# A change to a kernel

A Trainium2 kernel in raw Bass. Each change is traced through the code before it is run; then its result is given, and at the end why.

## The inputs

From the reference program:

~~~python
D_MODEL = 1024
BATCH = 1
SEQ = 1024
DEPTH = 1
CHUNK = 64
Q_BLOCK = 128
PLE_DIM = 256
D_FF = 4 * D_MODEL
EPS = 1e-6
GLA_HEADS = 4
GLA_DK = D_MODEL // 16
GLA_DV = D_MODEL // 8
GLA_GATE_RANK = 16
GLA_TAU = 16.0
GLA_WIDTH = GLA_HEADS * GLA_DV
MLA_HEADS = 8
MLA_NOPE = 64
MLA_ROPE = 32
MLA_V = 64
MLA_QK = MLA_NOPE + MLA_ROPE
MLA_Q_RANK = 256
MLA_KV_RANK = 128
MLA_WIDTH = MLA_HEADS * MLA_V
ROPE_THETA = 10000.0
D_MIX = GLA_WIDTH + MLA_WIDTH
IN_SPLITS = (GLA_HEADS * GLA_DK, GLA_HEADS * GLA_DK, GLA_WIDTH, GLA_GATE_RANK,
             GLA_WIDTH, MLA_Q_RANK, MLA_KV_RANK, MLA_ROPE)
D_IN = (GLA_HEADS * GLA_DK * 2 + GLA_WIDTH * 2 + GLA_GATE_RANK
        + MLA_Q_RANK + MLA_KV_RANK + MLA_ROPE)
CTX_LEN = 256
GRID_W = 64
N_MIXERS = 3
N_ATTN = (DEPTH + 2) // N_MIXERS
N_FNET = (DEPTH + 1) // N_MIXERS
N_RWKV = DEPTH // N_MIXERS
NORM_EPS = 1e-6
DA_HEADS = 8
DA_HEAD_DIM = D_MODEL // DA_HEADS // 2
ROPE_BASE = 10000.0
SUBLN_EPS = 1e-5
FN_GROUPS = 8
def setup_inputs(seed=0):
    out = dict(first_inputs(seed))
    for name, value in second_inputs(seed + 1).items():
        if name != "x":
            out[name + "_2"] = value
    return out
def setup_inputs(seed=0):
    import zlib
    import numpy as np
    out = dict(_drawn_inputs(seed))
    spreads = {}
    factors = {'gla_gate_b': 3.049,
     'mla_q_norm': 7.237,
     'mla_kv_norm': 3.843,
     'qk_norm_q': 6.832,
     'qk_norm_k': 6.745,
     'ple_norm': 4.795,
     'b_ple_gate': 4.874,
     'ctx_2': 8.0,
     'c_ctx_2': 7.507,
     'norm_gain_2': 8.0,
     'ada_b_2': 8.0,
     'final_gain_2': 7.722,
     'da_lam_q_2': 8.0,
     'da_lam_k_2': 8.0,
     'da_subln_gain_2': 22.15}
    for name, (base, spread) in spreads.items():
        noise = np.random.default_rng([zlib.crc32(name.encode()), seed]).standard_normal(out[name].shape)
        drawn = base * np.exp(spread * noise) if base else spread * noise
        out[name] = jnp.asarray(drawn.astype(out[name].dtype))
    for name, factor in factors.items():
        out[name] = (out[name] * factor).astype(out[name].dtype)
    return out
~~~

## The kernel

This version passes the check below. Parts that the changes do not touch are left out, as marked.

~~~python
from contextlib import ExitStack
import concourse.bass as bass
from concourse import mybir
F32 = mybir.dt.float32
F32R = mybir.dt.float32r
I32 = mybir.dt.int32
ALU = mybir.AluOpType
ACT = mybir.ActivationFunctionType
AX = mybir.AxisListType
P = 128
S = 1024
D = 1024
TT = S // P
KT = D // P
NCOL = 512
HALVES = S // NCOL
# ... lines 17 to 20 left out
MH, MNOPE, MROPE, MV, MQK = 8, 64, 32, 64, 96
MQR, MKVR = 256, 128
DH, DD = 8, 64
D_FF = 4096
LAMBDA_INIT = 0.2
SLOTS = 4
# ... lines 27 to 32 left out
        half, i = divmod(k, KT // 2)
        return self.halves[half][rows, i, cols]
class Chip:
    def __init__(self, nc, ctx):
        self.nc, self.ctx = nc, ctx
        self.used = []
        self.Xhi, self.Xlo = Tiles(), Tiles()
        self.out_stored = nc.alloc_semaphore("out_stored")
    def sb(self, name, shape, dt=F32, ctx=None, side=None):
        return (ctx or self.ctx).enter_context(self.nc.sbuf_tensor(name, shape, dt, side=side))
    def hold_x(self, name, ctx, halves=(0, 1)):
# ... lines 44 to 79 left out
    def load_head(self, sp, d, h, z, signal):
        q, k_hi, k_lo = (self.da[x][h % 2] for x in ("q", "k_hi", "k_lo"))
        hi, lo = d["dk_hi"][h, z], d["dk_lo"][h, z]
# ... lines 83 to 89 left out
    def banks(self, name, ctx, n=8):
        return [ctx.enter_context(self.nc.psum_tensor(f"{name}{i}", [P, NCOL], F32)) for i in range(n)]
    def sem(self, name, ctx):
        s = self.nc.alloc_semaphore(name)
        self.used.append(s)
        return s
# ... lines 96 to 129 left out
    def __init__(self, chip, name, ctx, groups, done=None):
# ... lines 131 to 133 left out
        self.hi = c.sb(f"{name}_w_hi", [P, 2, KT, NCOL], F32R, ctx=ctx)
        self.lo = c.sb(f"{name}_w_lo", [P, 2, KT, NCOL], F32R, ctx=ctx)
# ... lines 136 to 141 left out
        self.first = [sum(len(x) for x in groups[:g]) for g in range(len(groups) + 1)]
# ... lines 143 to 149 left out
        at = 0
# ... lines 151 to 181 left out
def product(nc, out, terms, cols, last_inc=None, ready=None):
    n = 0
    total = 3 * len(terms)
    for t, ((ah, al), (bh, bl)) in enumerate(terms):
        if ready:
            ready(t)
        for x, y in ((ah, bh), (ah, bl), (al, bh)):
            last = nc.tensor.matmul(out, x, y, start=(n == 0), stop=(n == total - 1))
            n += 1
    if last_inc is not None:
        last.then_inc(last_inc, 1)
    return last
# ... lines 194 to 201 left out
        sb = lambda n, s, dt=F32: c.sb("gf_" + n, s, dt, ctx=ctx, side="right")
        sem = lambda n: c.sem("gf_" + n, ctx)
# ... lines 204 to 226 left out
    def difference(self, slot, block_len, ref, sign=1):
# ... lines 228 to 317 left out
def project_and_prepare(nc, chip, a, d, first):
    c = chip
    GW = 256
# ... lines 321 to 330 left out
    FEATURE = (1, 2)
# ... lines 332 to 347 left out
    with ExitStack() as ctx:
        sb = lambda n, s, dt=F32: c.sb("pp_" + n, s, dt, ctx=ctx)
        sem = lambda n: c.sem("pp_" + n, ctx)
        free = c.H[:].rearrange("p a n -> p (a n)")
        zc = free[:, 0:TT * ZW].rearrange("p (t n) -> p t n", t=TT)
        at = TT * ZW
# ... lines 354 to 386 left out
        w_hi, w_lo = sb("w_hi", [P, KT, 2 * GW], F32R), sb("w_lo", [P, KT, 2 * GW], F32R)
# ... lines 388 to 396 left out
        w_hi_ready, w_lo_ready = sem("w_hi_ready"), sem("w_lo_ready")
# ... lines 398 to 414 left out
        tok_of = lambda t: slice(t * P, (t + 1) * P)
# ... lines 416 to 434 left out
        def result(n):
            g, o = outs[n]
            bank = p_bank[n % 2]
# ... lines 438 to 596 left out
        def _(act):
# ... lines 598 to 610 left out
            def take(n):
# ... lines 612 to 622 left out
                bank, held, _ = result(n)
# ... lines 624 to 910 left out
        def _(pe):
            def project(s):
# ... lines 913 to 915 left out
                bank = p_bank[n % 2][:, 0:NCOL if g in FEATURE else width(g)]
# ... lines 917 to 1009 left out
def gated_linear_attention(nc, chip, a, d, first):
    c = chip
    CH = 4
    UT = first.UT
    UNITS = [(h, p) for h in range(TT // CH) for p in range(GH // 2)]
    LEVELS, TAU, NQ = first.LEVELS, first.TAU, first.NQ
    CHUNKS = len(UNITS) * CH
    MOD_AT = 2
    BLOCKS = ([(0, 0, P, 0, P)] + [(1, at, 64, 0, 64) for at in range(0, P, 64)] +
              [(NQ - 1, at, 32, 0, 32) for at in range(0, P, 32)] + [(2, at, 16, 16, 16) for at in range(0, P, 32)])
    with ExitStack() as ctx:
        sb = lambda n, s, dt=F32: c.sb("gla_" + n, s, dt, ctx=ctx)
        sem = lambda n: c.sem("gla_" + n, ctx)
# ... lines 1023 to 1040 left out
        on = sb("on", [P, 2, CH, 2 * GDV])
# ... lines 1042 to 1058 left out
        scored, st_ready, st_used = sem("scored"), sem("st_ready"), sem("st_used")
# ... lines 1060 to 1072 left out
        def out_bank(u, half):
# ... lines 1074 to 1354 left out
        def _(pe):
# ... lines 1356 to 1363 left out
            def scores(n):
# ... lines 1365 to 1375 left out
                for lv, at, n_s, ahead, n_t in BLOCKS:
                    at_s, at_t = i * P + at, i * P + at + ahead
                    for hd in range(2):
# ... lines 1379 to 1382 left out
                        if (lv, at, n_s, ahead, n_t) == BLOCKS[-1]:
                            last.then_inc(scored, 1)
# ... lines 1385 to 1456 left out
def latent_attention(nc, chip, a, d):
# ... lines 1458 to 1460 left out
    PER = QT // 2
    U = MH * PER
    G = U // 2
    KB = QT + 1
    CHUNKS = 3
    BUF = 4
    W = 2 * P
    STEPS = range(-3, U + 3)
# ... lines 1469 to 1484 left out
                    out.append((slice(base + skip, base + W), j, place + j, skip, low, j == 0 and not low))
        return out
# ... lines 1487 to 1492 stand in the diff
        prob = sb("prob", [P, BUF, KB * P])
        pT_hi, pT_lo = sb("pT_hi", [P, 2, KB + 1, W], F32R), sb("pT_lo", [P, 2, KB + 1, W], F32R)
        o_low, o_sum = sb("o_low", [MV, NCOL]), sb("o_sum", [P, NCOL])
        low_score, sums, inv = (sb(x, [P, U, 2]) for x in ("low_score", "sums", "inv"))
# ... lines 1497 to 1502 left out
        mask_ready, mask_copied, scored, low_score_ready, exp_ready = (
            sem(x) for x in ("mask_ready", "mask_copied", "scored", "low_score_ready", "exp_ready"))
        inv_ready, prob_ready, turned, hi_ready, lo_ready = (
            sem(x) for x in ("inv_ready", "prob_ready", "turned", "hi_ready", "lo_ready"))
# ... lines 1507 to 1515 stand in the diff
            return slice(MV * (h % 2), MV * (h % 2) + MV)
# ... lines 1517 to 1520 left out
        def _(sp):
            for h in range(MH):
                if h >= 2:
                    sp.wait_ge(scored, 2 * PER * (h - 1))
# ... lines 1525 to 1528 left out
                for place, src in ((v[:, h % 2, :, 0], d["mv_hi"][h].rearrange("t p v -> p t v")),
                                   (v[:, h % 2, :, 1], d["mv_lo"][h].rearrange("t p v -> p t v"))):
# ... lines 1531 to 1536 stand in the diff
            sp.wait_ge(x_loaded, 16)
        @block.gpsimd
        def _(pool):
# ... lines 1540 to 1544 left out
            def normalize(u):
                pool.wait_ge(inv_ready, u + 1)
                if u >= 7 and u % 2:
                    pool.wait_ge(o_lo, (u - 5) // 2)
# ... lines 1549 to 1552 left out
            def low_out(g):
                x = rows_of(g)
                pool.wait_ge(o_hi, g + 1)
                pool.wait_ge(prob_ready, min(2 * g + 7, U))
                nc.gpsimd.tensor_tensor(place_of(c.Xlo, g), o_sum[x].rearrange("p (a n) -> p a n", n=W),
                                        place_of(c.Xhi, g).bitcast(F32), ALU.subtract).then_inc(o_lo, 1)
            for n in STEPS:
# ... lines 1560 to 1566 stand in the diff
            def score(u, z):
                h = u // PER
# ... lines 1569 to 1591 left out
                last.then_inc(scored, 1)
# ... lines 1593 to 1603 left out
            def values(n):
# ... lines 1605 to 1607 left out
                if half == 0:
                    pe.wait_ge(lo_ready, CHUNKS * n)
# ... lines 1610 to 1639 left out
        def _(act):
# ... lines 1641 to 1646 left out
            def exp(u, z):
                _, blocks, first = parts(u)[z]
                act.wait_ge(low_score_ready, 2 * u + z + 1)
                if u >= BUF:
                    act.wait_ge(turned, CHUNKS * (u - BUF + 1))
# ... lines 1652 to 1654 left out
            def high(u, i):
# ... lines 1656 to 1660 left out
                nc.scalar.activation(pT_hi[:, u // 2 % 2, place:place + blocks, b * P:(b + 1) * P],
                                     turn_bank[m % 2][:, 0:blocks * P].rearrange("p (j q) -> p j q", q=P), ACT.Copy)\
                    .then_inc(hi_ready, 1)
            def copy_low(g):
# ... lines 1665 to 1667 left out
                nc.scalar.activation(o_low[:], o_bank[MV:2 * MV, :], ACT.Copy).then_inc(o_low_ready, 1)
            def high_out(g):
                act.wait_ge(o_sum_ready, g + 1)
                nc.scalar.activation(place_of(c.Xhi, g), o_sum[rows_of(g)].rearrange("p (a n) -> p a n", n=W), ACT.Copy)\
                    .then_inc(o_hi, 1)
            for n in STEPS:
                if 0 <= n < U:
                    high(n, 0)
                    high(n, 1)
                if 0 <= n + 2 < U:
# ... lines 1678 to 1681 left out
                    high_out((n - 4) // 2)
                if 0 <= n < U:
# ... lines 1684 to 1689 stand in the diff
                blocks = parts(u)[z][1]
                dve.wait_ge(scored, 2 * u + z + 1)
# ... lines 1692 to 1696 left out
            def low(u, i):
                m = CHUNKS * u + i
# ... lines 1699 to 1701 left out
                nc.vector.tensor_tensor(pT_lo[where],
                                        turn_bank[m % 2][:, 0:blocks * P].rearrange("p (j q) -> p j q", q=P),
                                        pT_hi[where].bitcast(F32), ALU.subtract).then_inc(lo_ready, 1)
            def add(g):
                dve.wait_ge(o_low_ready, g + 1)
                if g:
                    dve.wait_ge(o_lo, g)
# ... lines 1709 to 1727 left out
class UpPlan:
    BLOCKS, WHOLE = D_FF // (2 * P), 2
# ... lines 1730 to 1740 left out
        self.first = [sum(sizes[:b]) for b in range(self.BLOCKS + 1)]
# ... lines 1742 to 1746 left out
    def slot(self, b, kj):
# ... lines 1748 to 1767 left out
    def stored_before(self, b, i):
        slot = self.stores(b)[i][3]
        return self.stored_upto(b - 1, slot) + sum(x[3] == slot for x in self.stores(b)[:i])
def residual_to_differential(nc, chip, a, d):
    c = chip
    G = D_FF // NCOL
# ... lines 1774 to 1777 left out
    w_out, w_up, w_down = a["w_out"][0], a["w_mlp_up"][0], a["w_mlp_down"][0]
    w_gate, w_proj = a["w_ple_gate"][0], a["w_ple_proj"][0]
    MLP_AT = HALVES * KT
    GATE_AT = MLP_AT
    PROJ_AT = GATE_AT + KT
    GATE2_AT = PROJ_AT + PK
    PROJ2_AT = GATE2_AT + KT
    DP_AT = PROJ2_AT + PK
# ... lines 1786 to 1789 left out
    DPG = len(GROUPS)
    CHUNKS = DP_AT + DPG * KT
# ... lines 1792 to 1802 left out
    first_of = [sum(x[0] < p for x in outs) for p in range(DPG)]
# ... lines 1804 to 1810 left out
    dp_chunk = lambda p, k: DP_AT + KT * p + k
    up = UpPlan()
    BLOCKS, WHOLE, UNITS, OPERANDS = up.BLOCKS, up.WHOLE, up.units, up.operands
    RAW = 2 * FT * HALVES
    RAWS = G * RAW
# ... lines 1816 to 1822 left out
        half, y = divmod(x, 2 * FT)
        which, j = divmod(y, FT)
        return g, which, j, half
    gate_chunk = lambda half, k: (GATE2_AT if half else GATE_AT) + k
    proj_chunk = lambda half, k: (PROJ2_AT if half else PROJ_AT) + k
    with ExitStack() as ctx:
        sb = lambda n, s, dt=F32: c.sb("rm_" + n, s, dt, ctx=ctx)
        sem = lambda n: c.sem("rm_" + n, ctx)
        with ExitStack() as early:
            h_hi, h_lo = (c.sb(f"rm_h_{x}", [P, FT, S], F32R, ctx=early) for x in ("hi", "lo"))
# ... lines 1833 to 1837 left out
        ctx_hi, ctx_lo = (c.sb(f"ctx_{x}", [P, KT, CTX], F32R, ctx=ctx) for x in ("hi", "lo"))
        dsb = lambda n, s, dt=F32: c.sb("dp_" + n, s, dt, ctx=ctx)
        out_hi = dsb("out_hi", [P, 2, NCOL])
# ... lines 1841 to 1844 left out
        w_hi, w_lo = sb("w_hi", [P, 2, KT, NCOL], F32R), sb("w_lo", [P, 2, KT, NCOL], F32R)
# ... lines 1846 to 1850 left out
        out_lo = act_r
# ... lines 1852 to 1861 left out
        out_bank = down_bank[0:3]
        turn_bank = (down_bank[3:5], up_bank[1:3], up_bank[1:3])
        dp_bank = (up_bank[0], down_bank[4], down_bank[1], down_bank[0], down_bank[3], down_bank[2])
        gate_bank = (down_bank[3], down_bank[4], down_bank[0])
# ... lines 1866 to 1868 left out
        w_hi_ready, w_lo_ready = sem("w_hi_ready"), sem("w_lo_ready")
        out_ready, out_added = sem("out_ready"), sem("out_added")
# ... lines 1871 to 1875 left out
            sem(x) for x in ("up_hi_ready", "up_lo_ready", "sum_ready", "unit_done", "first_copied", "post_done"))
        rectified, whole_ready, mixed_ready, mixed_hi_ready, mixed_lo_ready = (
# ... lines 1878 to 1885 stand in the diff
        gate_ready, proj_ready, logit_ready, sig_ready, mul_ready, ple_added, full_ready = (
            sem(x) for x in ("gate_ready", "proj_ready", "logit_ready", "sig_ready", "mul_ready", "ple_added", "full_ready"))
# ... lines 1888 to 1896 left out
        def rows(n):
            if n < MLP_AT:
                half, k = divmod(n, KT)
                return w_out[k * P:(k + 1) * P, half * NCOL:(half + 1) * NCOL]
# ... lines 1901 to 1922 left out
        tok_of = lambda t: slice(t * P, (t + 1) * P)
# ... lines 1924 to 1960 left out
        def raw_part(q, part):
            g, which, j, half = raw_of(q)
            if which == 0:
                return (w_hi, w_lo)[part][:, g % 2, HALVES * j + half]
            return inner_place(g, part)[:, j, cols_of(half)]
        def turned_place(i, t, part, k):
            if t >= TT:
                return (ctx_hi, ctx_lo)[part][:, k, tok_of(t - TT)]
            return (c.Xhi, c.Xlo)[part][:, k, tok_of(t)]
# ... lines 1970 to 1979 left out
            order = "p (x b a q) -> p b x a q" if in_order else "p (x a b q) -> p b x a q"
            return t.rearrange(order, a=2, b=2, q=16)[:, b]
# ... lines 1982 to 1996 stand in the diff
                sp.dma_start(place, w_up[kj * NCOL:(kj + 1) * NCOL, b * 2 * P:(b + 1) * 2 * P]
                             .rearrange("(k p) n -> p k n", p=P)).then_inc(up_loaded[up.slot(b, kj)], 16)
            def store_inner(b):
                for f, h, step, slot in up.stores(b):
                    sp.wait_ge(post_done, step)
                    sp.dma_start(d["inner"][2 * b + f][:, cols_of(h)], squares[slot]).then_inc(inner_stored[slot], 16)
            def load_raw(q):
# ... lines 2004 to 2009 left out
                if which and j == 0:
                    for slot in range(4):
# ... lines 2012 to 2020 stand in the diff
                load_pair(1, kj)
            for b in range(BLOCKS):
                if b + 2 < BLOCKS:
                    for kj in range(2):
                        load_pair(b + 2, kj)
                if b == BLOCKS - 1:
# ... lines 2027 to 2029 left out
            for q in range(8, RAWS):
                load_raw(q)
            for n in range(GATE_AT, GATE_AT + SLOTS):
                sp.wait_ge(up_lo_ready, OPERANDS + RAWS - 8 + n % SLOTS + 1)
                load(n)
            for n in range(GATE_AT + SLOTS, PROJ_AT + SLOTS):
# ... lines 2036 to 2077 left out
            for n in range(N):
                p = outs[n][0]
                m = dp_chunk(p + 1, n - first_of[p] + 2)
                if n - first_of[p] < KT and m < CHUNKS:
# ... lines 2082 to 2091 left out
                    swap(n)
                if n >= 1:
# ... lines 2094 to 2100 stand in the diff
                    if n == done_at[-2] + 1 + z:
                        c.load_head(sp, d, 0, z, c.z_loaded[z])
# ... lines 2103 to 2105 left out
        c.dp_stored = [(stored[i], 16 * sum(1 + has_low[m] for m in range(i, N, 2))) for i in range(2)]
        @block.gpsimd
# ... lines 2108 to 2114 stand in the diff
                                                       pair_member(hi, b, True).bitcast(F32), ALU.subtract)
                    last.then_inc(w_lo_ready, 1)
                    return
                nc.gpsimd.tensor_tensor(lo, stage[:, n % SLOTS], hi.bitcast(F32), ALU.subtract).then_inc(w_lo_ready, 1)
            def token_rstd(i, t):
                pool.wait_ge(squared[i], t + 1)
                nc.gpsimd.tensor_scalar(mean[:, i, t:t + 1], sum_at(t), 1.0 / D, EPS, ALU.mult, ALU.add)\
                    .then_inc(mean_ready[i], 1)
# ... lines 2123 to 2129 stand in the diff
                hi, lo = operand_parts(m)
                nc.gpsimd.tensor_tensor(by_k(lo), operand_source(m), by_k(hi).bitcast(F32), ALU.subtract)\
                    .then_inc(up_lo_ready, 1)
            def raw_low(q):
                pool.wait_ge(up_hi_ready, OPERANDS + q + 1)
                nc.gpsimd.tensor_tensor(raw_part(q, 1), raw_tile(q), raw_part(q, 0).bitcast(F32), ALU.subtract)\
# ... lines 2136 to 2141 left out
            for q in range(RAWS):
                raw_low(q)
            for n in range(GATE_AT, PROJ_AT):
# ... lines 2145 to 2149 left out
            def shifted_low(t):
                for b in range(2):
                    pool.wait_ge(full_ready, 2 * t + b + 1)
                    hi, lo = ((ctx_hi, ctx_lo) if t >= TT else (c.Xhi.halves[b], c.Xlo.halves[b]))
                    ks = slice(4 * b, 4 * b + 4) if t >= TT else slice(0, 4)
                    tok = tok_of(t - TT if t >= TT else t)
                    nc.gpsimd.tensor_tensor(lo[:, ks, tok], full[b].rearrange("p (k n) -> p k n", n=P),
                                            hi[:, ks, tok].bitcast(F32), ALU.subtract).then_inc(x_lo_ready[2], 1)
# ... lines 2158 to 2180 left out
        def _(act):
            def split(n):
                act.wait_ge(loaded[n % SLOTS], 16 * loads_of(n))
                hi, _ = parts(n)
                p = (n - DP_AT) // KT
                if p in (0, 1):
                    act.wait_ge(gate_ready, TT * (p + 1))
                elif p >= 2:
                    act.wait_ge(result_ready, done_at[p - 2])
                if p >= 0 and sorted_columns(p):
# ... lines 2191 to 2193 left out
                    last.then_inc(w_hi_ready, 1)
                    return
                nc.scalar.activation(hi, stage[:, n % SLOTS], ACT.Copy).then_inc(w_hi_ready, 1)
# ... lines 2197 to 2213 left out
            def operand_high(m):
# ... lines 2215 to 2217 left out
                if b < WHOLE:
                    act.wait_ge(up_loaded[up.slot(b, i % 2)], 16 * (b // 2 + 1))
                else:
                    kind, x = up.LEFT[i]
                    if kind == "raw":
                        act.wait_ge(up_loaded[up.slot(b, x[0])], 16 * (b // 2 + 1))
                    else:
                        act.wait_ge(sum_ready, 4 * (b - WHOLE) + x + 1)
                nc.scalar.activation(by_k(operand_parts(m)[0]), operand_source(m), ACT.Copy).then_inc(up_hi_ready, 1)
            def mixed_high(k, i):
                act.wait_ge(mixed_ready, 4 * k + (0, 2, 1, 3).index(i) + 1)
                nc.scalar.activation(mixed(i, 0, k), term[i], ACT.Copy).then_inc(mixed_hi_ready, 1)
            def copy_first(b):
# ... lines 2231 to 2233 left out
                nc.scalar.activation(first_product, unit_bank(b, 0)[:], ACT.Copy).then_inc(first_copied, 1)
            def rectify(b, i, bank):
                act.wait_ge(unit_done, up.unit(b, i if b < WHOLE else 4) + 1)
                _, _, _, slot = up.stores(b)[i]
                n = up.stored_before(b, i)
                if n:
                    act.wait_ge(inner_stored[slot], 16 * n)
                nc.scalar.activation(squares[slot], bank[:], ACT.Relu).then_inc(rectified, 1)
            def raw_high(q):
                g, which, j, half = raw_of(q)
                act.wait_ge(raw_loaded[q % 8], 16 * raw_count(q))
# ... lines 2245 to 2248 left out
                elif q == RAW:
                    act.wait_ge(post_done, up.posts)
# ... lines 2251 to 2257 stand in the diff
                act.wait_ge(out_added, TT + t + 1)
                square(0, t)
# ... lines 2260 to 2263 left out
            act.wait_ge(out_ready, 2 * TT)
# ... lines 2265 to 2275 left out
            for b in range(WHOLE, BLOCKS):
                ahead = range(up.first[b + 1], up.first[b + 2]) if b + 1 < BLOCKS else ()
# ... lines 2278 to 2299 left out
            def pt_high(h):
                for k in range(PK):
                    act.wait_ge(pt_turned, PK * h + k + 1)
                    nc.scalar.activation(pT_hi[:, k, cols_of(h)], pt_bank[k][:], ACT.Copy).then_inc(pt_hi_ready, 1)
# ... lines 2304 to 2310 left out
            def copy(n):
# ... lines 2312 to 2317 left out
                nc.scalar.activation(x[:, r % 2], dp_bank[n % NBANK][:], ACT.Copy).then_inc(copied, 1)
# ... lines 2319 to 2374 left out
        def _(dve):
# ... lines 2376 to 2379 left out
            def x_low(i, t, b):
                dve.wait_ge(x_hi_ready[i], KT * t + 4 * (b + 1))
                for j in range(4):
                    k = 4 * b + j
                    nc.vector.scalar_tensor_tensor(out=c.Xlo[:, k, tok_of(t)], in0=turn_bank[i][b][:, tok_of(j)],
                                                   scalar=c.gains[:, 1 + i, k:k + 1],
                                                   in1=c.Xhi[:, k, tok_of(t)].bitcast(F32), op0=ALU.mult,
                                                   op1=ALU.subtract).then_inc(x_lo_ready[i], 1)
# ... lines 2388 to 2393 left out
            for n in range(HALVES * TT):
                half, t = divmod(n, TT)
                dve.wait_ge(out_ready, n + 1)
# ... lines 2397 to 2402 left out
            def whole(k, kj, h, place):
                nc.vector.tensor_tensor(place, c.Xhi[:, 4 * kj + k, cols_of(h)].bitcast(F32),
                                        c.Xlo[:, 4 * kj + k, cols_of(h)].bitcast(F32), ALU.add).then_inc(whole_ready, 1)
# ... lines 2406 to 2443 left out
            def square_rectified(b, i):
                dve.wait_ge(rectified, 4 * b + i + 1 if b < WHOLE else 4 * WHOLE + b - WHOLE + 1)
                slot = up.stores(b)[i][3]
                nc.vector.tensor_tensor(squares[slot], squares[slot], squares[slot], ALU.mult).then_inc(post_done, 1)
            def square_of(b, i, value):
                slot = up.stores(b)[i][3]
# ... lines 2450 to 2454 left out
            def sums_up(b):
                bank = [unit_bank(b, i)[:] for i in range(4)]
# ... lines 2457 to 2459 left out
                nc.vector.tensor_tensor(u2, bank[1], first_product, ALU.add).then_inc(post_done, 1)
                dve.wait_ge(unit_done, up.unit(b, 2) + 1)
                dve.wait_ge(post_done, up.post(b, 0) + 1)
                nc.vector.tensor_tensor(second_sum, bank[2], u2, ALU.add).then_inc(post_done, 1)
            def outputs_up(b, i):
                bank = [unit_bank(b, x)[:] for x in range(4)]
# ... lines 2466 to 2506 left out
            def add_bias(n):
                half = n // TT
                dve.wait_ge(gate_ready, n + 1)
                nc.vector.tensor_tensor(logit[:, n % 2], gate_bank[n % 3][:], bias[:, cols_of(half)], ALU.add)\
                    .then_inc(logit_ready, 1)
            def pt_low(h):
                dve.wait_ge(pt_hi_ready, PK * (h + 1))
                for k in range(PK):
                    nc.vector.tensor_tensor(pT_lo[:, k, cols_of(h)], pt_bank[k][:], pT_hi[:, k, cols_of(h)].bitcast(F32),
                                            ALU.subtract).then_inc(pt_lo_ready, 1)
# ... lines 2517 to 2574 left out
            def low(n):
                dve.wait_ge(hi_ready, n + 1)
                stored_before(dve, n)
                lo, hi = (t[:, n % 2, 0:width(n)] for t in (out_lo, out_hi))
                if outs[n][1] == "q":
                    nc.vector.scalar_tensor_tensor(out=lo, in0=source(n), scalar=Q_SCALE, in1=hi, op0=ALU.mult,
                                                   op1=ALU.subtract).then_inc(lo_ready, 1)
                else:
                    nc.vector.tensor_tensor(lo, source(n), hi, ALU.subtract).then_inc(lo_ready, 1)
# ... lines 2584 to 2591 left out
        def _(pe):
            def turn(i, t):
                pe.wait_ge(scaled_ready[i], t + 1)
                for b in range(2):
                    if t and i == 2:
                        pe.wait_ge(full_ready, 2 * (t - 1) + b + 1)
                    elif t:
                        pe.wait_ge(x_lo_ready[i], KT * (t - 1) + 4 * (b + 1))
# ... lines 2600 to 2614 stand in the diff
                n = 0
                for (ah, al), (bh, bl) in terms:
                    for x, y in ((ah, bh), (ah, bl), (al, bh)):
                        last = nc.tensor.matmul(bank, x, y, start=(start and n == 0), stop=(stop and n == 3 * len(terms) - 1),
                                                skip_group_check=True)
                        n += 1
                last.then_inc(signal, 1)
            def weight_terms(m, x):
                hi, lo = operand_parts(m)
                return [((hi[:, tok_of(k)], lo[:, tok_of(k)]), (right(x, 0, k), right(x, 1, k))) for k in range(4)]
# ... lines 2625 to 2660 left out
            for n, (g, t, half) in enumerate(downs):
# ... lines 2662 to 2667 left out
                else:
                    pe.wait_ge(post_done, up.bank_read(BLOCKS - 2, 3) if n == 0 else up.bank_read(BLOCKS - 1, n - 1))
                hi, lo = (inner_place(g, x) for x in range(2))
                product(nc, down_bank[n % 5][:],
                        [((hi[:, j, tok_of(t)], lo[:, j, tok_of(t)]),
                          (w_hi[:, g % 2, HALVES * j + half], w_lo[:, g % 2, HALVES * j + half])) for j in range(FT)],
# ... lines 2674 to 2676 left out
            def gate(n):
                half, t = divmod(n, TT)
                if n < 3:
# ... lines 2680 to 2686 stand in the diff
                for k in range(PK):
                    for t in range(4):
                        last = nc.tensor.transpose(pt_bank[k][:, tok_of(t)], pt[:, t, k * P:(k + 1) * P], c.ident[:])
                    last.then_inc(pt_turned, 1)
            def project(n):
# ... lines 2692 to 2697 left out
                if n == 4:
                    pe.wait_ge(pt_lo_ready, 2 * PK)
# ... lines 2700 to 2706 stand in the diff
            gate(1)
            turn_p(0)
# ... lines 2709 to 2717 left out
            def result(n):
# ... lines 2719 to 2732 left out
                for k in range(KT):
                    ww = w_hi[:, p % 2, k], w_lo[:, p % 2, k]
# ... lines 2735 to 2737 left out
                    else:
                        xs = ((ctx_hi[:, k, :], ctx_lo[:, k, :]) if kind == "context" else
# ... lines 2740 to 2746 stand in the diff
                    pe.wait_ge(x_lo_ready[2], 2 * TT)
                if outs[n][1] == "context":
# ... lines 2749 to 2755 left out
class HeadNorm:
    ZS, RING, HALF = 4, 3, TT // HALVES
    def __init__(self, chip, d, ctx, weights, subln_gain):
        c = chip
        self.c, self.nc, self.d, self.subln_gain = c, c.nc, d, subln_gain
        self.weights = [weights[k * P:(k + 1) * P, g * NCOL:(g + 1) * NCOL] for g in range(HALVES) for k in range(KT)]
        with ExitStack() as placed:
# ... lines 2763 to 2773 left out
            self.sq_hi, self.sq_lo = (sb(f"sq_{x}", [P, self.RING, NCOL], F32R) for x in ("hi", "lo"))
# ... lines 2775 to 2778 left out
        self.w_hi = [hi0[:, k] for k in range(KT)] + [hi1[:, k] for k in range(KT)]
        self.w_lo = [lo0[:, k] for k in range(KT)] + [lo1[:, k] for k in range(KT - 1)] + [last[:]]
        self.rs, self.rs_hi, self.rs_lo = self.sq[0:DH, 0], self.sq_hi[0:DH, 0], self.sq_lo[0:DH, 0]
        self.eps = c.da_sums[:, :, 1]
        sem = lambda name: c.sem("hn_" + name, ctx)
# ... lines 2784 to 2786 left out
        self.w_hi_ready, self.w_lo_ready = sem("w_hi_ready"), sem("w_lo_ready")
# ... lines 2788 to 2800 left out
        half, h = divmod(n, DH)
# ... lines 2802 to 2807 left out
    def load_weights(self, sp, n):
        if n >= SLOTS:
            sp.wait_ge(self.w_lo_ready, n - SLOTS + 1)
        sp.dma_start(self.stage[:, n % SLOTS], self.weights[n]).then_inc(self.w_loaded[n % SLOTS], 16)
    def split_hi(self, act, n):
        act.wait_ge(self.w_loaded[n % SLOTS], 16 * (n // SLOTS + 1))
        self.nc.scalar.activation(self.w_hi[n], self.stage[:, n % SLOTS], ACT.Copy).then_inc(self.w_hi_ready, 1)
    def split_lo(self, pool, n):
        pool.wait_ge(self.w_hi_ready, n + 1)
        self.nc.gpsimd.tensor_tensor(self.w_lo[n], self.stage[:, n % SLOTS], self.w_hi[n].bitcast(F32), ALU.subtract)\
            .then_inc(self.w_lo_ready, 1)
# ... lines 2819 to 2835 left out
        half, h = divmod(n, DH)
# ... lines 2837 to 2854 left out
        half, h = divmod(n, DH)
# ... lines 2856 to 2873 left out
    def inverse_roots(self, act, half):
# ... lines 2875 to 2881 left out
        nc.scalar.activation(self.rs_hi, self.rs, ACT.Copy).then_inc(self.rs_hi_ready, 1)
# ... lines 2883 to 2886 left out
    def wide(self, pe, n):
        half, h = divmod(n, DH)
# ... lines 2889 to 2891 left out
        bank = self.wide_bank[n % 2][:]
# ... lines 2893 to 2901 left out
def differential_attention(nc, chip, a, d, hn):
    c = chip
    K = S + CTX
    KB = K // P
    QT = S // P
    N = DH * QT
    CHUNKS = -(-KB // 4)
# ... lines 2909 to 2915 left out
    with ExitStack() as ctx:
        sb = lambda n, s, dt=F32: c.sb("da_" + n, s, dt, ctx=ctx)
        sem = lambda n: c.sem("da_" + n, ctx)
# ... lines 2919 to 2931 left out
        scored, low_score_ready, exp_ready = sem("scored"), sem("low_score_ready"), sem("exp_ready")
# ... lines 2933 to 3167 left out
def head_norm_project(nc, chip, a, d, out, hn):
# ... lines 3169 to 3175 left out
    with ExitStack() as ctx:
        sem = lambda n: c.sem("hp_" + n, ctx)
# ... lines 3178 to 3180 left out
        result_ready, gated, added, norm_summed, mean_ready, rstd_ready, out_ready = (
# ... lines 3182 to 3293 left out
        def _(dve):
# ... lines 3295 to 3305 left out
            def add(n):
# ... lines 3307 to 3309 left out
                bank = banks[n % QT2][:]
# ... lines 3311 to 3359 left out
        ctx.enter_context(nc.allow_non_contiguous_dma(reason="gains and transposed results"))
# ... lines 3361 to 3378 left out
        first = GlaFirst(c, held)
# ... lines 3380 to 3430 left out
~~~

## The check

Each version is built for the chip and then run in the instruction-level simulator with its race detector on. The run must end, and the outputs must be finite and agree with the reference within bounds. A version can fail by a data race, a semaphore race, a deadlock, NaN or inf, wrong values, a read of memory that it has not written, or a refusal by the build. The simulator fills memory that was never written with NaN and refuses most reads of bytes that still belong to an earlier tile. The race detector takes semaphore waits and drains, with what follows from them, as order. Queue order serves between TensorE's matmuls and transposes, except in the row-tile case below; on another engine it does not order a compute instruction's write after an earlier compute instruction's read, whatever the distance. It also counts as data races, when nothing orders them, two engines on one PSUM bank and 32-partition quadrant, reads included; two matmuls from different row tiles of one tiling mode into one bank and quadrant; and two Pool instructions in which different Q7 cores both read or both write the same 16 partitions, the cores being counted from each operand's start partition. A wait on an engine's compute instruction covers its earlier compute instructions. Most reads of SBUF or PSUM bytes last written under another tensor's name are refused, padding included.

## Change 1, to the kernel above

~~~diff
--- before.py
+++ after.py
@@ -1487,6 +1487,8 @@
     with ExitStack() as ctx:
         sb = lambda n, s, dt=F32: c.sb("ma_" + n, s, dt, ctx=ctx)
         sem = lambda n: c.sem("ma_" + n, ctx)
+        with ExitStack() as early:
+            c.out_hi, c.out_lo = (c.sb(f"ma_out_{x}", [P, KT, NCOL], F32R, ctx=early) for x in ("hi", "lo"))
         sb("qk_place", [P, 4, 2, S])
         q_hi, q_lo, k_hi, k_lo, qk_loaded = c.q_hi, c.q_lo, c.k_hi, c.k_lo, c.qk_loaded
         v = sb("v", [P, 2, TT, 2, MV], F32R)
@@ -1507,9 +1509,13 @@
         x_loaded = sem("x_loaded")
         mod_scale = sb("mod_scale", [P, 2, KT])
         mod_loaded, mod_ready = sem("mod_loaded"), sem("mod_ready")
+        raw_out = sb("raw_out", [P, KT, NCOL])
+        out_loaded = [sem(f"out_loaded{i}") for i in range(2)]
+        out_hi_ready, out_lo_ready = sem("out_hi_ready"), sem("out_lo_ready")
         o_ready, o_low_ready, o_sum_ready, o_hi, o_lo = (
             sem(x) for x in ("o_ready", "o_low_ready", "o_sum_ready", "o_hi", "o_lo"))
         block = ctx.enter_context(nc.Block())
+        weights_at = lambda n: range(2 * (n - U + 3), 2 * (n - U + 4)) if U - 3 <= n <= U else ()
         score_tile = lambda u, z: early_scores if z else late_scores[u % 2]
         def rows_of(g):
             h = 2 * g // PER
@@ -1531,6 +1537,9 @@
                     sp.dma_start(place.bitcast(F32), src).then_inc(v_loaded[h % 2], 16)
                 if h == 1:
                     sp.dma_start(c.H[:], a["x"][0].rearrange("(t p) n -> p t n", p=P)).then_inc(x_loaded, 16)
+            for i in range(2):
+                sp.dma_start(raw_out[:, 4 * i:4 * i + 4], a["w_out"][0][i * NCOL:(i + 1) * NCOL, 0:NCOL]
+                             .rearrange("(k p) n -> p k n", p=P)).then_inc(out_loaded[i], 16)
             for i in range(2):
                 for place, at in ((c.mod_bias[:, i], 0), (mod_scale[:, i], D)):
                     sp.dma_start(place, d["mod_row"][i, at:at + D].rearrange("(k p) -> p k", p=P)).then_inc(mod_loaded, 16)
@@ -1560,7 +1569,14 @@
                 if 0 <= n + 2 < U:
                     normalize(n + 2)
                 if n >= 4 and n % 2 == 0:
+                    if n > U - 3:
+                        pool.wait_ge(out_lo_ready, min(2 * (n - U + 3), KT))
                     low_out((n - 4) // 2)
+                for k in weights_at(n):
+                    pool.wait_ge(o_lo, (n - 4) // 2 + 1)
+                    pool.wait_ge(out_hi_ready, k + 1)
+                    nc.gpsimd.tensor_tensor(c.out_lo[:, k], raw_out[:, k], c.out_hi[:, k].bitcast(F32), ALU.subtract)\
+                        .then_inc(out_lo_ready, 1)
         @block.tensor
         def _(pe):
             pe.wait_ge(mask_copied, 2)
@@ -1684,6 +1700,11 @@
                     high(n, 2)
                 if n + 3 < U:
                     exp(n + 3, 0)
+                for k in weights_at(n):
+                    if k == 0:
+                        act.wait_ge(scored, 2 * U)
+                    act.wait_ge(out_loaded[k // 4], 16)
+                    nc.scalar.activation(c.out_hi[:, k], raw_out[:, k], ACT.Copy).then_inc(out_hi_ready, 1)
         @block.vector
         def _(dve):
             def row_min(u, z):
@@ -1878,8 +1899,9 @@
             sem(x) for x in ("rectified", "whole_ready", "mixed_ready", "mixed_hi_ready", "mixed_lo_ready"))
         inner_stored = [sem(f"inner_stored{i}") for i in range(4)]
         raw_loaded = loaded + up_loaded
-        raw_count = lambda q: (MLP_AT // SLOTS if q % 8 < 4 else BLOCKS // 2) + q // 8 + 1
-        loads_of = lambda n: n // SLOTS + 1 + (RAWS // 8 if n >= GATE_AT else 0)
+        raw_count = lambda q: ((MLP_AT - KT) // SLOTS if q % 8 < 4 else BLOCKS // 2) + q // 8 + 1
+        made = lambda n: n - KT + 1
+        loads_of = lambda n: (n - KT) // SLOTS + 1 + (RAWS // 8 if n >= GATE_AT else 0)
         down_ready, down_added = sem("down_ready"), sem("down_added")
         bias_loaded, pt_loaded = sem("bias_loaded"), [sem(f"pt_loaded{i}") for i in range(2)]
         pt_turned, pt_hi_ready, pt_lo_ready = sem("pt_turned"), sem("pt_hi_ready"), sem("pt_lo_ready")
@@ -1982,15 +2004,15 @@
         @block.sync
         def _(sp):
             def load(n):
-                if n >= SLOTS:
-                    sp.wait_ge(w_lo_ready, n - SLOTS + 1)
+                if n >= KT + SLOTS:
+                    sp.wait_ge(w_lo_ready, made(n - SLOTS))
                 sp.dma_start(stage[:, n % SLOTS], rows(n)).then_inc(loaded[n % SLOTS], 16)
             def load_p(h):
                 sp.dma_start(pt, a["p"][0, 0, h * NCOL:(h + 1) * NCOL, :].rearrange("(t p) n -> p t n", p=P))\
                     .then_inc(pt_loaded[h], 16)
             def load_pair(b, kj):
                 if b == 1:
-                    sp.wait_ge(w_lo_ready, MLP_AT)
+                    sp.wait_ge(w_lo_ready, made(MLP_AT - 1))
                 elif b:
                     sp.wait_ge(up_lo_ready, up.pair_split(b - 2, kj))
                 place = pair_tile(up.slot(b, kj)).rearrange("p a n -> p (a n)").rearrange("p (k n) -> p k n", k=4)
@@ -2012,9 +2034,9 @@
                         sp.wait_ge(inner_stored[slot], 16 * up.stored_upto(2 * g + 1, slot))
                 sp.dma_start(raw_tile(q), d["inner"][at][:, cols_of(half)] if which else
                              w_down[at * P:(at + 1) * P, cols_of(half)]).then_inc(raw_loaded[q % 8], 16)
-            for n in range(MLP_AT):
+            for n in range(KT, MLP_AT):
                 load(n)
-                if n == KT:
+                if n == KT + SLOTS - 1:
                     for kj in range(2):
                         load_pair(0, kj)
             for kj in range(2):
@@ -2094,7 +2116,7 @@
                     store(n - 1)
                 if n == done_at[-2]:
                     sp.wait_ge(result_ready, n)
-                    sp.wait_ge(w_lo_ready, CHUNKS)
+                    sp.wait_ge(w_lo_ready, made(CHUNKS - 1))
                     for i in range(2):
                         sp.wait_ge(stored[i], 16 * sum(1 + has_low[m] for m in range(i, n, 2)))
                 for z in range(2):
@@ -2108,7 +2130,7 @@
         def _(pool):
             def split_lo(n):
                 hi, lo = parts(n)
-                pool.wait_ge(w_hi_ready, n + 1)
+                pool.wait_ge(w_hi_ready, made(n))
                 if n >= DP_AT and sorted_columns((n - DP_AT) // KT):
                     for b in range(2):
                         last = nc.gpsimd.tensor_tensor(pair_member(lo, b, True), pair_member(stage[:, n % SLOTS], b, False),
@@ -2123,7 +2145,7 @@
                 pool.wait_ge(mean_ready[i], t + 1)
                 nc.gpsimd.tensor_tensor(rstd[:, i, t:t + 1], mean[:, i, t:t + 1], c.minus_half[:, 0:1], ALU.pow)\
                     .then_inc(rstd_ready[i], 1)
-            for n in range(MLP_AT):
+            for n in range(KT, MLP_AT):
                 split_lo(n)
             def operand_low(m):
                 pool.wait_ge(up_hi_ready, m + 1)
@@ -2251,7 +2273,7 @@
                     for slot in (2, 3):
                         act.wait_ge(inner_stored[slot], 16 * up.stored_upto(BLOCKS - 1, slot))
                 nc.scalar.activation(raw_part(q, 0), raw_tile(q), ACT.Copy).then_inc(up_hi_ready, 1)
-            for n in range(MLP_AT):
+            for n in range(KT, MLP_AT):
                 split(n)
             act.wait_ge(out_ready, TT)
             for t in range(TT):
@@ -2600,15 +2622,18 @@
                     for j in range(4):
                         last = nc.tensor.transpose(turn_bank[i][b][:, tok_of(j)], scaled[:, tok_of(4 * b + j)], c.ident[:])
                     last.then_inc(turned[i], 1)
-            def by_tile(bank, t, slot, signal, first=None):
-                product(nc, bank[:], [((c.Xhi[:, k, tok_of(t)], c.Xlo[:, k, tok_of(t)]),
-                                       (w_hi[:, slot, k], w_lo[:, slot, k])) for k in range(KT)], NCOL, signal,
-                        (lambda k: pe.wait_ge(w_lo_ready, first + k + 1)) if first is not None else None)
+            def by_tile(bank, t, weights, signal, first=None):
+                hi, lo = weights
+                product(nc, bank[:], [((c.Xhi[:, k, tok_of(t)], c.Xlo[:, k, tok_of(t)]), (hi[:, k], lo[:, k]))
+                                      for k in range(KT)], NCOL, signal,
+                        (lambda k: pe.wait_ge(w_lo_ready, made(first + k))) if first is not None else None)
+            slot_of = lambda i: (w_hi[:, i], w_lo[:, i])
             for n in range(HALVES * TT):
                 half, t = divmod(n, TT)
                 if n >= 3:
                     pe.wait_ge(out_added, n - 2)
-                by_tile(out_bank[n % 3], t, 1 - half, out_ready, half * KT if t == 0 else None)
+                by_tile(out_bank[n % 3], t, slot_of(0) if half else (c.out_hi, c.out_lo), out_ready,
+                        KT if half and t == 0 else None)
                 if half and t:
                     turn(0, t - 1)
             def chain(bank, terms, start, stop, signal):
@@ -2680,7 +2705,7 @@
                     pe.wait_ge(down_added, DOWNS - 4 + n)
                 else:
                     pe.wait_ge(logit_ready, n - 2)
-                by_tile(gate_bank[n % 3], t, half, gate_ready, gate_chunk(half, 0) if t == 0 else None)
+                by_tile(gate_bank[n % 3], t, slot_of(half), gate_ready, gate_chunk(half, 0) if t == 0 else None)
             def turn_p(h):
                 pe.wait_ge(pt_loaded[h], 16)
                 pe.wait_ge(*((pt_lo_ready, PK) if h else (x_lo_ready[1], KT * TT)))
@@ -2700,7 +2725,7 @@
                 product(nc, proj_bank[n % 2][:],
                         [((pT_hi[:, k, tok_of(t)], pT_lo[:, k, tok_of(t)]), (proj_hi[:, k], proj_lo[:, k]))
                          for k in range(PK)], NCOL, proj_ready,
-                        (lambda k: pe.wait_ge(w_lo_ready, proj_chunk(half, k) + 1)) if t == 0 else None)
+                        (lambda k: pe.wait_ge(w_lo_ready, made(proj_chunk(half, k)))) if t == 0 else None)
             pe.wait_ge(x_lo_ready[1], KT)
             gate(0)
             turn(1, TT - 1)
@@ -2740,7 +2765,7 @@
                               (c.Xhi[:, k, cols_of(at)], c.Xlo[:, k, cols_of(at)]))
                         terms.append((tuple(y[:, tok_of(f)] for y in ww), xs))
                 product(nc, dp_bank[n % NBANK][:, 0:width(n)], terms, width(n), result_ready,
-                        (lambda k: pe.wait_ge(w_lo_ready, dp_chunk(p, k) + 1)) if n == first_of[p] else None)
+                        (lambda k: pe.wait_ge(w_lo_ready, made(dp_chunk(p, k)))) if n == first_of[p] else None)
             pe.wait_ge(x_lo_ready[2], TT)
             for n in range(N):
                 if n == FT:
~~~

### Trace

1. The hunks in order.
 - 1487: `c.out_hi`, `c.out_lo` ([P, 8, 512] F32R, 16 KiB per partition each) are taken in a stack `early` that closes at once, just before `qk_place`.
 - 1507: adds `raw_out` (16 KiB), `out_loaded` (2), `out_hi_ready`, `out_lo_ready` and `weights_at`.
 - 1531: SP issues two DMAs of `w_out` columns 0:512.
 - 1560: Pool splits low parts, with waits around `low_out`.
 - 1684: ACT makes the high parts.
 - 1878: `raw_count`, `made` and `loads_of` drop the eight early loads.
 - 1982 to 2108: SP loads from KT; `load_pair(0, kj)` moves after four loads; waits go through `made`.
 - 2108 to 2251: Pool and ACT split from KT.
 - 2600 to 2740: `by_tile` takes a weight pair; half 0 reads `c.out_hi`/`c.out_lo`; waits go through `made`.

2. Place of the new weights. Closing `early` frees 32 KiB, and `sb("qk_place", [P, 4, 2, S])` takes 4*2*1024*4 = 32768 bytes, the same span. The names say that `c.q_hi` through `c.k_lo` live there. So `c.out_hi` overlays operands that `score` reads. Can ACT overwrite them early? Before k = 0 it has `act.wait_ge(scored, 2 * U)`. With U = 32 that is 64, and `last.then_inc(scored, 1)` comes once per (u, z), 64 in all. The semaphore rides on the matmul, so it marks completion. The q/k loads precede those matmuls through `qk_loaded`, whose wait is not printed. Overwriting is ordered after every score.

3. Pool's write of `c.out_lo` follows `pool.wait_ge(out_hi_ready, k + 1)`, hence follows the same `scored` wait. Its `in0`, `raw_out`, is DMA data that ACT waited for with `out_loaded[k // 4] >= 16`, so Pool has it through ACT's increment. Chunks 0..3 come from DMA 0 and 4..7 from DMA 1: rows `i * NCOL:(i + 1) * NCOL` are 512 rows, four chunks. One DMA goes on each semaphore, so 16 means landed.

4. `weights_at`. STEPS runs -3..34. n = 29 gives (0, 1), 30 gives (2, 3), 31 gives (4, 5), 32 gives (6, 7); others are empty. All eight chunks are made once.

5. Does a new wait close a cycle? ACT at n = 29 waits for 64 scores. By then it has issued `exp(31, 0)` at n = 28, and the hidden part under `if 0 <= n + 2 < U:` appears to hold the z = 1 exp for u = 31, which needs the last score itself. PE's steps are not fully printed, but nothing printed makes a score wait for the new increments.
 Pool at n = 29 asks `o_lo >= (25)//2 + 1 = 13`; `low_out(12)` ran at n = 28, the 13th increment. At n = 30 it first waits `out_lo_ready >= 2`, its own two, runs `low_out(13)`, then asks for 14. n = 31 asks for 14; n = 32 asks for 6 low parts, then 15 `o_lo`. n = 34 asks for `min(10, 8)` = 8, the total. Every target is met by earlier Pool work.
 ACT's `high_out(13)` at n = 30 depends on `o_sum_ready`, and DVE's `add(13)` waits `o_lo >= 13`, from n = 28. No back edge runs through the new work.

6. Pool neighbours. The Trainium skill's GPSIMD page says consecutive Pool instructions do not synchronise the Q7 cores. The new split covers all 128 partitions from partition 0 in every operand, while `low_out` may start at row 64. Each is fenced from the other: `o_lo` before the splits, `out_lo_ready` before `low_out`. No printed `normalize` follows the splits, since n + 2 < U ends at n = 29, before that step's splits.

7. Operands. The ACT copy and the Pool subtract are SBUF to SBUF, F32R outputs with fp32 views on read, the form the old `split`/`split_lo` have. Neither touches PSUM.

8. Space in this phase. Printed or implied: H 32, X 64, qk 32, v 8, prob 18, pT 40, o 4, `raw_out` 16: 214 KiB, plus small ones. The Trainium skill's SBUF page gives 224 active and about 208 after the descriptor scratch. Is this a refusal? The passing residual stage keeps X 64, H 32, w 64, h 32, plus eight raw tiles of at least 2 KiB (16): about 208 KiB before ident, gains and the rest. That estimate assumes unprinted aliasing does not shrink it, but it suggests that the scratch is not taken off in full here. Allocation lines are partly hidden, so the total cannot be formed exactly; this stays a real risk, not a finding.

9. Survival into the next stage. `residual_to_differential` first opens its own `early` with `h_hi`, `h_lo`, 32 KiB in all, and later puts `ctx_hi`, `ctx_lo` and the `dp_` buffers there. If both stages start at the same stack height, `c.out_hi`/`c.out_lo` lie exactly on h. `raw_high` writes h only with the down-projection inputs, after inner results are stored, long after the first eight out products; the ctx and dp buffers are used later still. Most of lines 1833 to 1861 and the lines that fix the bases are left out. The printed names give no early writer of that span, and reads use the names that wrote the bytes.

10. Renumbered counts. `made(8)` = 1, `made(15)` = 8. `load(12)` waits `made(8)` = 1, freeing slot 0. `loads_of(8)` = 1, `loads_of(12)` = 2. `raw_count(0)` = 8//4 + 0 + 1 = 3, the third load on `loaded[0]`. `loads_of(16)` = 2 + 1 + RAWS//8, consistent. `load_pair(1)` waits `made(15)` = 8, all out splits. The final SP wait is `made(CHUNKS - 1)` = CHUNKS - 8, the total.

11. PE. For n = 0..7 `first` is None and the weights were finished in the previous block. At n = 8 `first` = 8 and the wait is `made(8 + k)` = 1 + k. Slot 0 is used for half 1 before (`1 - half` = 0) and after. Gate passes `gate_chunk`, with `made` applied inside; projection and dp likewise.

12. `load_pair(0, kj)` formerly followed load(8), which waited for a split; now nothing waits before it. Does its tile hold live data? Its placement is not printed; it carried no guard of its own, and half 0 reads only `c.out_hi`/`c.out_lo` and X.

13. Weighing: order, counts and waits hold in every printed place. The riskiest new access is ACT's overwrite of the q/k span, closed by `act.wait_ge(scored, 2 * U)`. What remains is unseen: the SBUF total and the stack bases. The forecast is a pass, with a build refusal for space as the main alternative.

Verdict before the run: it passes the check (chance of passing: 69 in 100).

### Result

The version passed the check. It also gave the right result on a Trainium2 chip.

## Why change 1 passed

A near version failed with a data race:

~~~text
RaceCondition: Serialization hazard (Pool instruction with Q7 core 4 reading SBUF partitions 64-79 then Pool instruction with Q7 core 0 reading SBUF partitions 64-79): the earlier instruction is Pool instruction #267 and engine Pool is only synchronized with Pool instructions through #263 when the current instruction issues; two Q7 cores both reading, or both writing, the same 16 SBUF partitions at the same time can corrupt data and hang the Pool engine (seen on trn2 hardware). Make the Pool engine wait for the earlier instruction's completion before it issues the current one.
Earlier instruction:
[cut]
~~~

From that version to this one:

~~~diff
--- before.py
+++ after.py
@@ -1570,6 +1570,9 @@
                     normalize(n + 2)
                 if n >= 4 and n % 2 == 0:
+                    if n > U - 3:
+                        pool.wait_ge(out_lo_ready, min(2 * (n - U + 3), KT))
                     low_out((n - 4) // 2)
                 for k in weights_at(n):
+                    pool.wait_ge(o_lo, (n - 4) // 2 + 1)
                     pool.wait_ge(out_hi_ready, k + 1)
                     nc.gpsimd.tensor_tensor(c.out_lo[:, k], raw_out[:, k], c.out_hi[:, k].bitcast(F32), ALU.subtract)\
~~~

The easiest place to break is Pool, where the new splits sit beside `low_out`. A split takes all 128 partitions from partition 0, so partitions 64-79 belong to core 4. `rows_of` returns `slice(MV * (h % 2), MV * (h % 2) + MV)`. For an odd head `low_out` therefore starts at 64 and core 0 takes 64-79.

The rule comes from the message: two Q7 cores both reading, or both writing, the same 16 partitions need a wait on the earlier instruction's completion. The Trainium skill's GPSIMD page adds that consecutive Pool instructions are no barrier between cores.

The near version lacks the two waits, and its message has core 4 and then core 0 on 64-79. The pair is likely a split followed by `low_out(14)` at n = 32 (taking U = 32, as the trace does). `add(g)` waits `o_lo` at g, so Pool was probably ordered only through `low_out(13)`, before the splits of n = 30 and 31.

Here `min(2 * (n - U + 3), KT)` gives 6 at n = 32, exactly the splits already issued, and 8 at n = 34. The opposite order is closed by `pool.wait_ge(o_lo, (n - 4) // 2 + 1)`: 15 at n = 32, the count after `low_out(14)`. Removing only one of the two waits is not run.

The trace in hindsight. The forecast was right. Step 6 decided it: it set the start-0 splits against a `low_out` that "may start at row 64" and named both fences. Steps 4 and 5 supply their counts; recounted, the targets 13, 14, 14, 15 for `o_lo` and 2, 6, 8 for `out_lo_ready` hold. Step 13 ranked the overwrite of the q/k span as riskiest; the near run failed at the Pool fences instead.

The result settles the space doubt of step 8 (214 KiB recounted) and the hidden placements behind steps 9 and 12 for this build. Steps 2, 5, 8, 9 and 12 leaned on left-out lines: where `c.q_hi` lies, ACT's exp for z = 1, the allocations, the stack bases and the pair tiles.

To carry over. When a full-partition Pool instruction is added beside Pool work that starts at partition 64, check for a completion wait in both directions, and count each target against the instructions already issued at that step.
